# A change to a kernel

A Trainium2 kernel in raw Bass. Each change is traced through the code before it is run; then its result is given, and at the end why.

## The inputs

From the reference program:

~~~python
D_MODEL = 1024
BATCH = 1
SEQ = 256
DEPTH = 1
GRID_W = 64
CTX_LEN = 256
N_Q_HEADS = 8
N_KV_HEADS = 2
HEAD_DIM = 64
GROUP = N_Q_HEADS // N_KV_HEADS
ATTN_DIM = N_Q_HEADS * HEAD_DIM
KV_DIM = N_KV_HEADS * HEAD_DIM
CONV_DIM = D_MODEL - ATTN_DIM
MIX_DIM = ATTN_DIM + CONV_DIM
CONV_K = 3
OFF_K = ATTN_DIM
OFF_V = OFF_K + KV_DIM
OFF_B = OFF_V + KV_DIM
OFF_C = OFF_B + CONV_DIM
OFF_U = OFF_C + CONV_DIM
MIX_IN_DIM = OFF_U + CONV_DIM
D_FF = 2816
N_MOD = 9
ROPE_THETA = 10000.0
Q_BLOCK = 128
ATTN_SCALE = HEAD_DIM ** -0.5
EPS = 1e-6
A_GROUPS = 4
A_GROUP_DIM = 128
A_WIDTH = A_GROUPS * A_GROUP_DIM
CHUNK = 128
N_HEADS = 4
HEAD_DIM_2 = 128
B_WIDTH = N_HEADS * HEAD_DIM_2
KV_LATENT = 256
ROT_DIM = HEAD_DIM_2 // 4
IDX_HEADS = 4
IDX_DIM = 64
IDX_ROT = IDX_DIM // 4
TOPK_MAX = 256
ROPE_THETA_2 = 500000.0
N_BRANCHES = 2
PEER_HEADS = 8
PEER_KEY_DIM = 256
PEER_HALF = PEER_KEY_DIM // 2
N_KEYS = 128
N_EXPERTS = N_KEYS * N_KEYS
PEER_TOPK = 16
PEER_BLOCK = 128
def setup_inputs(seed=0):
    out = dict(first_inputs(seed))
    for name, value in second_inputs(seed + 1).items():
        if name != "x":
            out[name + "_2"] = value
    return out
def setup_inputs(seed=0):
    import zlib
    import numpy as np
    out = dict(_drawn_inputs(seed))
    spreads = {}
    factors = {'norm_ffn1': 3.909,
     'q_norm': 5.591,
     'k_norm': 5.942,
     'attn_out_norm': 3.184,
     'conv_out_norm': 3.26,
     'norm_ffn2': 3.898,
     'norm1_g_2': 2.845,
     'v_norm_g_2': 26.821,
     'v_norm_b_2': 25.757,
     'kv_norm_g_2': 8.0,
     'q_norm_g_2': 8.0,
     'k_norm_g_2': 8.0,
     'norm2_g_2': 37.784,
     'spatial_b_2': 3.754}
    for name, (base, spread) in spreads.items():
        noise = np.random.default_rng([zlib.crc32(name.encode()), seed]).standard_normal(out[name].shape)
        drawn = base * np.exp(spread * noise) if base else spread * noise
        out[name] = __import__('jax').numpy.asarray(drawn.astype(out[name].dtype))
    for name, factor in factors.items():
        out[name] = (out[name] * factor).astype(out[name].dtype)
    return out
~~~

## The kernel

This version passes the check below. Parts that the changes do not touch are left out, as marked.

~~~python
from contextlib import ExitStack
import numpy as np
import concourse.bass as bass
from concourse import mybir
F32 = mybir.dt.float32
U32 = mybir.dt.uint32
I32 = mybir.dt.int32
ALU = mybir.AluOpType
ACT = mybir.ActivationFunctionType
AX = mybir.AxisListType.X
EPS = 1e-6
BIG = 1e30
NS = 8
NSP = 4
# ... lines 15 to 23 left out
KC = {}
KCN = 0
for _n, _w in [("ident", 128), ("ones", 128), ("blk", 128), ("perm1", 128), ("perm2", 128), ("perm3", 128),
               ("cos1", 256), ("sin1", 256), ("cap", 512), ("iota", 16), ("inv2", 1), ("inv3", 1)]:
    KC[_n] = (KCN, KCN + _w)
    KCN += _w
class Queue:
    def __init__(self, sem):
        self.sem, self.count, self.items, self.seen = sem, 0, [], {}
    def wait(self, *tokens):
        for t in tokens:
            if t is None:
                continue
            if isinstance(t, list):
                self.wait(*t)
                continue
            sem, value = t
            if self.seen.get(sem.name, 0) >= value:
                continue
            self.seen[sem.name] = value
            self.items.append(lambda e, s=sem, v=value: e.wait_ge(s, v))
    def do(self, fn, *tokens):
        self.wait(*tokens)
        self.count += 1
        self.items.append(lambda e: fn(e).then_inc(self.sem, 1))
        return (self.sem, self.count)
    def quiet(self, fn, *tokens):
        self.wait(*tokens)
        self.items.append(fn)
    def dma(self, dst, src, sem, *tokens):
        self.wait(*tokens)
        self.items.append(lambda e: e.dma_start(dst, src).then_inc(sem, 16))
# ... lines 56 to 58 left out
def program(nc, T, out, dbg=None):
    ctx = ExitStack()
    with ctx:
        def sb(name, shape, dt=F32):
            return ctx.enter_context(nc.sbuf_tensor(name, shape, dt))
        def sem(name):
            return ctx.enter_context(nc.semaphore(name))
        pe, dv, ac, po, sp = (Queue(sem("q_" + n)) for n in ("pe", "dve", "act", "pool", "sp"))
        psum = [ctx.enter_context(nc.psum_tensor(f"ps{i}", [128, 512], F32)) for i in range(8)]
        ring = sb("ring", [128, NS, 1024])
# ... lines 69 to 71 left out
        WF, HF, AA = (sb(n, [128, w]) for n, w in (("WF", 8192), ("HF", 8192), ("AF", 11264)))
        WS = WR[:, :].rearrange("p (s h c) -> p s h c", s=NSP, h=2)
        Hs = HR[:, :].rearrange("p (h k t) -> p h k t", h=2, k=8)
        XT = sb("XT", [128, 8, 512])
        AB = sb("AB", [128, 6144])
        F = sb("F", [128, 3, 512])
        cv = sb("cv", [128, CVN])
        kc = sb("kc", [128, KCN])
# ... lines 80 to 85 stand in the diff
        sg = sb("sg", [128, 2, 512])
        small = sb("small", [128, 64])
        def C(n):
            return cv[:, CV[n][0]:CV[n][1]]
        def K(n):
            return kc[:, KC[n][0]:KC[n][1]]
        free = {i: None for i in range(8)}
        turn = [0, [0, 1, 2, 3, 4, 5]]
        held = set()
        def bank():
            while True:
                b = turn[1][turn[0] % len(turn[1])]
                turn[0] += 1
                if b not in held:
                    return b
        s_w = [sem(f"w{i}") for i in range(NS)]
        s_hi, s_lo = sem("s_hi"), sem("s_lo")
        raw_free = []
        ws_free = []
        hooks = []
        def fetch(src, n_cols, *first):
            n = len(raw_free)
            dst = ring[:, n % NS, 0:n_cols]
            sp.dma(dst, src, s_w[n % NS], raw_free[n - NS] if n >= NS else None, *first)
            raw_free.append(None)
            return dst, (s_w[n % NS], 16 * (n // NS + 1)), n
        def load(src, nk, nc_):
            dst, t, n = fetch(src, nk * nc_)
            return dst.rearrange("p (k c) -> p k c", k=nk), t, n
        def load_split(src, nk, nc_):
            cols = nk * nc_
            dst, (ws, wv), n = fetch(src, cols)
            m = len(hooks)
            hook = ([], [])
            hooks.append(hook)
            ac.items.append(lambda e: [f(e) for f in hook[0]])
            dv.items.append(lambda e: [f(e) for f in hook[1]])
            at = hooks[max(0, m - AHEAD)]
            hi, lo = WS[:, m % NSP, 0, 0:cols], WS[:, m % NSP, 1, 0:cols]
            gone = ws_free[m - NSP] if m >= NSP else None
            at[0].append(lambda e: e.wait_ge(ws, wv))
            if gone:
                at[0].append(lambda e: e.wait_ge(*gone))
            at[0].append(lambda e: e.copy(hi, dst).then_inc(s_hi, 1))
            at[1].append(lambda e: e.wait_ge(s_hi, m + 1))
            at[1].append(lambda e: e.tensor_tensor(lo, dst, hi.bitcast(F32), ALU.subtract).then_inc(s_lo, 1))
            raw_free[n] = (s_lo, m + 1)
            ws_free.append(None)
            return [v.rearrange("p (k c) -> p k c", k=nk) for v in (hi, lo)], (s_lo, m + 1), m
        def mm3(o, l, r, first, last, *tokens, mark=False):
            for i, (a, b_) in enumerate(((0, 0), (0, 1), (1, 0))):
# ... lines 137 to 141 left out
        def group(o, pairs, *tokens):
            n = len(pairs)
            for i, (l, r) in enumerate(pairs):
                f = (lambda e, l=l, r=r, i=i: e.matmul(o, l, r, start=(i == 0), stop=(i == n - 1)))
                if i == n - 1:
                    t = pe.do(f, *tokens)
                else:
                    pe.quiet(f, *tokens)
            return t
# ... lines 151 to 154 left out
            return t
        def parts(dst, src, *tokens):
            t = dv.do(lambda e: e.tensor_copy(dst[0], src), *tokens)
            return dv.do(lambda e: e.tensor_tensor(dst[1], src, dst[0].bitcast(F32), ALU.subtract), t)
        def Hp(k, a, b_):
            return (Hs[:, 0, k, a:b_], Hs[:, 1, k, a:b_])
        s_c = sem("s_c")
        ncst = [0]
# ... lines 163 to 184 stand in the diff
                if i == 72:
# ... lines 186 to 233 stand in the diff
                if mul is None:
                    t1 = dv.do(lambda e: e.tensor_scalar(r, src, inv, EPS, ALU.mult, ALU.add), self.t)
                    free[self.b] = t1
                else:
                    t1 = dv.do(lambda e: e.scalar_tensor_tensor(out=r, in0=src, scalar=inv, in1=mul[0],
                                                                op0=ALU.mult, op1=ALU.mult), self.t, mul[1])
                    free[self.b] = t1
                    t1 = dv.do(lambda e: e.tensor_scalar(r, r, EPS, None, ALU.add), t1)
                t2 = dv.do(lambda e: e.reciprocal(r, r), t1)
                t3 = ac.do(lambda e: e.activation(r, r, ACT.Sqrt), t2)
                return r, t3
        def rms(srcs, N, inv, toks, lhs="ones"):
            a = Squares(N, len(srcs), lhs)
            for s, t in zip(srcs, toks):
                a.add(s, t)
            return a.root(inv)
        ft = [None, None, None]
        nf = [0]
        def modulated(gain, ishift, N, toks, ht_free, root=None):
# ... lines 253 to 262 stand in the diff
            def rest(k, f, td):
                done.append(parts(Hp(k, 0, N), F[:, f, 0:N], td, ht_free))
                ft[f] = done[-1]
            for k in range(8):
                f = nf[0] % 3
                nf[0] += 1
                for s in range(N // 256):
                    a = slice(256 * s, 256 * s + 256)
                    td = dv.do(lambda e, k=k, s=s, a=a, f=f: e.scalar_tensor_tensor(
                        out=F[:, f, a], in0=XT[:, k, a], scalar=co[:, k, s:s + 1], in1=r[:, a],
                        op0=ALU.mult, op1=ALU.mult), tc, tr, toks[k], ft[f])
                    td = ac.do(lambda e, k=k, s=s, a=a, f=f: e.activation(
                        F[:, f, a], F[:, f, a], ACT.Identity, bias=sh[:, k, s:s + 1]), td)
                if late:
                    rest(*late)
                late = (k, f, td)
            rest(*late)
            return done
        def scaled(gain, srcs, N, toks, rr, dst, *ws):
            r, tr = rr
            return [dv.do(lambda e, k=k: e.scalar_tensor_tensor(
                out=dst(k), in0=srcs[k], scalar=C(gain)[:, k:k + 1], in1=r, op0=ALU.mult, op1=ALU.mult),
                tr, toks[k], *ws) for k in range(len(srcs))]
        def plain(gain, srcs, N, toks, inv, dst, *ws, lhs="ones"):
            return scaled(gain, srcs, N, toks, rms(srcs, N, inv, toks, lhs), dst, *ws)
        def scaled_parts(gain, srcs, N, toks, rr, dst, *ws):
            r, tr = rr
            done = []
            for k in range(len(srcs)):
                f = nf[0] % 3
                nf[0] += 1
                td = dv.do(lambda e, k=k, f=f: e.scalar_tensor_tensor(
                    out=F[:, f, 0:N], in0=srcs[k], scalar=C(gain)[:, k:k + 1], in1=r, op0=ALU.mult,
                    op1=ALU.mult), tr, toks[k], ft[f])
                done.append(parts(dst(k), F[:, f, 0:N], td, *ws))
                ft[f] = done[-1]
            return done
        def project(wsrc, rhs, N, toks, *ws):
            b = bank()
            nk = len(rhs)
            at = 0
            while at < nk:
                n = min(8, nk - at)
                (wh, wl), tw, m = load_split(wsrc[:, at * 128:(at + n) * 128], n, 128)
                for k in range(n):
                    i = at + k
                    t = mm3(psum[b][:, 0:N], (wh[:, k, :], wl[:, k, :]), rhs[i], i == 0, i == nk - 1,
                            tw, free[b], toks[i], *ws, mark=(k == n - 1))
                ws_free[m] = t
                at += n
# ... lines 313 to 319 stand in the diff
            tm, new = None, [None] * 8
            for rn, js in enumerate(rounds):
                at = []
                for i, j in enumerate(js):
                    b1, t1 = project(T[win][j], [Hp(k, 0, N) for k in range(8)], N, h)
                    b2, t2 = project(T[win][22 + j], [Hp(k, 0, N) for k in range(8)], N, h)
                    q = j % 2
                    ta = ac.do(lambda e, q=q, b1=b1: e.activation(sg[:, q, 0:N], psum[b1][:, 0:N], ACT.Silu),
                               t1, sgt[q])
                    free[b1] = ta
                    td = dv.do(lambda e, q=q, b2=b2: e.tensor_tensor(
                        sg[:, q, 0:N], sg[:, q, 0:N], psum[b2][:, 0:N], ALU.mult), ta, t2)
                    free[b2] = td
                    sgt[q] = td = parts((Ar[:, 0, i, :], Ar[:, 1, i, :]), sg[:, q, 0:N], td, act_free)
                    at.append(td)
                    ada_tiles(more[0])
# ... lines 336 to 343 stand in the diff
                    for s in range(N // 256):
                        a = slice(256 * s, 256 * s + 256)
                        td = dv.do(lambda e, d=d, s=s, a=a, b=b: e.scalar_tensor_tensor(
                            out=XT[:, d, a], in0=psum[b][:, a], scalar=m2h[:, d, s:s + 1], in1=XT[:, d, a],
                            op0=ALU.mult, op1=ALU.add), t, tm, new[d])
                    free[b] = td
                    new[d] = td
                    ada_tiles(more[1])
                    if after and rn == len(rounds) - 1:
                        after(d, td)
                act_free = t
            return new, t
        def copy_out(eng, dst, b, src, *tokens):
            if eng is ac:
                t = ac.do(lambda e: e.copy(dst, src), *tokens)
            else:
                t = dv.do(lambda e: e.tensor_copy(dst, src), *tokens)
            free[b] = t
            return t
        dumps = []
        def dump(name, ap, *toks):
            if dbg is not None and name in dbg:
                dumps.append((dbg[name], ap))
                s = sem("dbg_" + name)
# ... lines 368 to 377 stand in the diff
                    acc[:] = [Squares(N, 8) for _ in range(n_acc)]
                acc[0].add(XT[:, d, 0:N], td)
# ... lines 380 to 386 stand in the diff
        def fill(n=1):
            for _ in range(n):
                if todo:
                    todo.pop(0)()
        def together(*gens, each=1):
            gens = list(gens)
            while gens:
                for g in list(gens):
                    try:
                        next(g)
# ... lines 397 to 402 stand in the diff
        gb = AA[:, 2560:3584].rearrange("p (j t) -> p j t", j=4)
        gc = AA[:, 3584:4608].rearrange("p (j t) -> p j t", j=4)
        pz = AA[:, 4608:4608 + 4 * 258].rearrange("p (j t) -> p j t", j=4)
        cs = AA[:, 5640:6664].rearrange("p (j t) -> p j t", j=4)
        aT = AA[:, 6664:7688].rearrange("p (j t) -> p j t", j=4)
        tmp_at = [AA[:, 7688:8200].rearrange("p (j t) -> p j t", j=2)]
        Pb = AA[:, 8200:10248].rearrange("p (j s) -> p j s", j=4)
        PT = AB[:, 0:2048].rearrange("p (j k q) -> p j k q", j=2, k=2 * 2)
        def MX(k):
            return Hp(k, 256, 512)
        aa_free = t_pe
        tok = {}
        H256 = [Hp(k, 0, 256) for k in range(8)]
        H512 = [Hp(k, 0, 512) for k in range(8)]
        def natural(src, dst, ntok, h):
            (wh, wl), tw, m = load_split(src, 8, 128)
            b = bank()
            for i in range(ntok):
                t = group3(psum[b][:, 128 * i:128 * i + 128],
                           [Hp(k, 128 * i, 128 * i + 128) for k in range(8)],
                           [(wh[:, k, :], wl[:, k, :]) for k in range(8)], tw, free[b], h)
            ws_free[m] = t
            return b, t
        for j in range(4):
            b, t = project(T["mi"][j], H256, 256, h)
            tok["q", j] = copy_out(ac, qT[:, j, :], b, psum[b][:, 0:256], t, aa_free)
        for j in range(2):
            b, t = project(T["mi"][4 + j], H512, 512, h)
            tok["k", j] = copy_out(ac, kT[:, j, :], b, psum[b][:, :], t, aa_free)
        b, t = natural(T["mi"][6], None, 4, h)
        tok["v"] = copy_out(ac, vN.rearrange("p j d -> p (j d)"), b, psum[b][:, :], t, aa_free)
        hx_free = t
        tz = po.do(lambda e: e.memset(AA[:, 4608:4608 + 4 * 258], 0.0), aa_free)
        def conv_tile(j, which):
            def f():
                b, t = project(T["mi"][7 + j + 4 * which], H256, 256, h)
                tok["ht"] = t
                if which == 0:
                    tok["gb", j] = copy_out(ac, gb[:, j, :], b, psum[b][:, 0:256], t, aa_free)
                elif which == 1:
                    tok["gc", j] = copy_out(ac, gc[:, j, :], b, psum[b][:, 0:256], t, aa_free)
                else:
                    free[b] = tok["p", j] = dv.do(lambda e: e.tensor_tensor(
                        pz[:, j, 1:257], gc[:, j, :], psum[b][:, 0:256], ALU.mult), t, tok["gc", j], tz)
            return f
# ... lines 448 to 459 stand in the diff
            return dv.do(lambda e: e.tensor_tensor(dst, dst, tmp[:, ti, :], ALU.add), t2)
        def head_norm(key, X, gain, N, inv, lhs, rot, ti):
            a = Squares(N, 1, lhs)
            a.add(X, tok[key])
            yield
            rr = a.root(inv)
            yield
            (t,) = scaled(gain, [X], N, [tok[key]], rr, lambda k: X)
# ... lines 468 to 470 left out
        rot1 = ("perm1", K("cos1"), K("sin1"))
# ... lines 472 to 474 left out
                 head_norm(("k", 1), kT[:, 1, :], "kn", 512, 1.0 / 64, "blk", rot1, 1))
        def softmax_rows(Sap, Pap, n, scale, *toks):
            c = 4 * (n % 8)
            m, nm, su, ri = (small[:, c + i:c + i + 1] for i in range(4))
            t1 = dv.do(lambda e: e.reduce_max(m, Sap, AX), *toks)
            t2 = dv.do(lambda e: e.tensor_scalar(nm, m, -scale, None, ALU.mult), t1)
            t3 = ac.do(lambda e: e.activation(Pap, Sap, ACT.Exp, bias=nm, scale=scale, accum_out=su), t2, *toks)
            t4 = dv.do(lambda e: e.reciprocal(ri, su), t3)
# ... lines 483 to 489 stand in the diff
            state = {}
            def front(n):
                hd, i = items[n]
                q = n_sm[0] % 4
                state[n] = (q, score(hd, i, P_[:, q, :], n_sm[0], p_use[q]))
                n_sm[0] += 1
            def back(n):
                hd, i = items[n]
                q, tp = state[n]
                b = bank()
                for k in range(nk):
                    t = pe.do(lambda e, k=k: e.transpose(
                        psum[b][:, 128 * k:128 * k + 128], P_[:, q, 128 * k:128 * k + 128], K("ident")),
                        tp, free[b])
                p_use[q] = t
                state["c", hd, i] = copy_out(
                    ac, PT_[:, hd % 2, :, 128 * i:128 * i + 128], b,
                    psum[b][:, 0:128 * nk].rearrange("p (k q) -> p k q", k=nk), t, pt_use[hd % 2])
            def pv(hd):
                pt_use[hd % 2] = values(hd, [state["c", hd, 0], state["c", hd, 1]])
                finish(hd, pt_use[hd % 2])
# ... lines 511 to 521 left out
        def score1(hd, i, P_, n, pu):
            o, j, kv = 64 * (hd % 2), hd // 2, hd // 4
            b = bank()
# ... lines 525 to 527 left out
            tp, rd = softmax_rows(psum[b][:, :], P_, n, 0.125, t, pu, aa_free)
            free[b] = rd
            return tp
        bo = [None]
        def values1(hd, ts):
            o, kv = 64 * (hd % 2), hd // 4
            if hd % 2 == 0:
                bo[0] = bank()
                held.add(bo[0])
            b = bo[0]
            return group(psum[b][o:o + 64, 0:256],
                         [(vN[:, k, 64 * kv:64 * kv + 64], PT[:, hd % 2, k, :]) for k in range(4)],
                         ts, tok["v"], free[b])
        def finish1(hd, t):
            if hd % 2:
                b = bo[0]
                held.discard(b)
                tok["a", hd // 2] = copy_out(ac, aT[:, hd // 2, :], b, psum[b][:, 0:256], t)
# ... lines 546 to 548 left out
        cvw = C("conv")
        def conv(j):
# ... lines 551 to 553 left out
            for i in (1, 2):
                t = dv.do(lambda e, i=i: e.scalar_tensor_tensor(
                    out=cs[:, j, :], in0=pz[:, j, i:i + 256], scalar=cvw[:, 3 * j + i:3 * j + i + 1],
                    in1=cs[:, j, :], op0=ALU.mult, op1=ALU.add), t)
# ... lines 558 to 561 left out
        def convs():
            for j in range(4):
                while ("gb", j) not in tok:
# ... lines 565 to 567 left out
        while todo:
            fill(1)
        a1, a2 = Squares(256, 4), Squares(256, 4)
        for j in range(4):
            a2.add(cs[:, j, :], tok["c", j])
        r2 = a2.root(1.0 / 512)
        for j in range(4):
            a1.add(aT[:, j, :], tok["a", j])
        cb = scaled_parts("con", [cs[:, j, :] for j in range(4)], 256, [tok["c", j] for j in range(4)], r2,
                          lambda k: MX(4 + k), hx_free)
# ... lines 578 to 585 stand in the diff
            b, t = project(T["mo"][d], [MX(4 + k) for k in range(4)] + [MX(k) for k in range(4)], 256, cb + ca)
            free[b] = td = dv.do(lambda e, d=d, b=b: e.scalar_tensor_tensor(
                out=XT[:, d, 0:256], in0=psum[b][:, 0:256], scalar=M[:, 40 + d, 0:1], in1=XT[:, d, 0:256],
# ... lines 589 to 600 stand in the diff
        rb = acc[1].root(1.0 / 1024, (rsq, t))
        ft[0] = t
        xs = [XT[:, k, 0:256] for k in range(8)]
        x = scaled("g_fin", xs, 256, x, ra, lambda k: XT[:, k, 0:256])
        nf[0] = 0
        ft[0] = x[7]
        dump("x3", XT[:, :, :], x)
        h = scaled_parts("g_n1", xs, 256, x, rb, lambda k: Hp(k, 0, 256), t_pe)
# ... lines 609 to 625 left out
        PT2 = AB[:, 0:1024].rearrange("p (j k q) -> p j k q", j=2, k=2)
        rt = AB[:, 2048:3328].rearrange("p (j t) -> p j t", j=5)
        ang = AB[:, 3584:3840]
        posf = AB[:, 3840:4096]
        gt = sgx = XT[:, :, 256:512]
        ya_p = [(Hs[:, 0, k, 256:512], Hs[:, 1, k, 256:512]) for k in range(4)]
        yb_p = [(Hs[:, 0, 4 + k, 256:512], Hs[:, 1, 4 + k, 256:512]) for k in range(4)]
        aa_free = t_pe
# ... lines 634 to 640 left out
        def tables():
            t0 = dv.do(lambda e: e.tensor_copy(posf, posi), c2_in)
            for i, inv in enumerate(("inv3", "inv2")):
                o = 2 - 2 * i
                sn, cn, nn = rt[:, o, :], rt[:, o + 1, :], rt[:, 4, :]
                t1 = dv.do(lambda e, inv=inv: e.tensor_scalar(ang, posf, K(inv), None, ALU.mult), t0, c_in)
                t1 = dv.do(lambda e, nn=nn: e.tensor_scalar(nn, ang, 1.0 / TWO_PI, MAGIC, ALU.mult, ALU.add), t1)
                t1 = dv.do(lambda e, nn=nn: e.tensor_scalar(nn, nn, MAGIC, None, ALU.subtract), t1)
                for cc in (C1, C2, C3):
                    t1 = dv.do(lambda e, nn=nn, cc=cc: e.scalar_tensor_tensor(
                        out=ang, in0=nn, scalar=-cc, in1=ang, op0=ALU.mult, op1=ALU.add), t1)
# ... lines 652 to 660 left out
        def proj2(key, n, dst, func=None):
# ... lines 662 to 685 left out
        wp, tw, m = load_split(T["w2w"], 8, 4)
# ... lines 687 to 700 left out
        def choose(i):
            t = None
            for hd in range(4):
                o = 64 * (hd % 2)
                b = bank()
                tp = pe.do(lambda e, b=b, o=o, hd=hd: e.matmul(
                    psum[b][:, 0:256], qi[o:o + 64, hd // 2, 128 * i:128 * i + 128], ki[o:o + 64, :],
                    start=True, stop=True), tok["qi", hd // 2], tok["ki"], free[b])
                ta = free[b] = ac.do(lambda e, b=b, hd=hd: e.activation(
# ... lines 710 to 720 left out
            src = scr[:, i, :]
            for r in range(8):
                t = dv.do(lambda e, r=r, src=src: e.max(mx[:, i, 8 * r:8 * r + 8], src), t)
                if r < 7:
                    t = dv.do(lambda e, r=r, src=src: e.match_replace(
                        wk[:, i, :], mx[:, i, 8 * r:8 * r + 8], src, -3e38), t)
                    src = wk[:, i, :]
# ... lines 728 to 742 left out
        def keys():
# ... lines 744 to 753 left out
            wk_, tw, s = load(T["wuk"][0], 2, 128)
# ... lines 755 to 802 left out
        def gated(c):
            while ("u", 3) not in tok:
                fill(1)
            s_ = st[:, 8 * c:8 * c + 8]
# ... lines 807 to 819 left out
            for g in range(4):
                tp = pe.do(lambda e, g=g: e.matmul(
# ... lines 822 to 839 left out
        tm = []
# ... lines 841 to 865 left out
        s_k = sem("s_k")
# ... lines 867 to 880 left out
        turn[1] = [0, 1, 2, 3]
        turn[0] = 0
# ... lines 883 to 895 left out
        idx = AB[:, 4096:4352].bitcast(U32).rearrange("p (a b) -> p a b", a=2)
# ... lines 897 to 929 left out
        def route(t_, hd):
# ... lines 931 to 935 left out
            for p in range(2):
                j = 2 * hd + p
                tp = pe.do(lambda e, p=p, j=j: e.matmul(
# ... lines 939 to 942 left out
            for p in range(2):
                s_ = sub[:, u, 128 * p:128 * p + 128]
# ... lines 945 to 951 left out
            c_ = top[:, 1, :].unsqueeze(1).broadcast_to([128, 16, 16])
# ... lines 953 to 975 left out
            tok["idx", t_, hd] = dv.do(lambda e: e.tensor_copy(idx[:, t_, 16 * hd:16 * hd + 16], isel[:, 0, :]), t)
# ... lines 977 to 990 left out
        late = [turned(yN, xs, x2, t_, half_) for t_ in range(2) for half_ in range(2)]
# ... lines 992 to 1017 left out
        s_g = [sem(f"g{i}") for i in range(NB)]
        g_use = {}
        order = list(range(NB))
        def gather(tab, t_, k):
            n = order.pop(0)
            buf, start = gbuf[n]
            cnt, before = g_use.get(n, (0, None))
            po.wait(tok["wq_all"] if start == "wq" else start, before, tok["idx", t_, k // 16])
# ... lines 1026 to 1035 left out
        def second(p):
# ... lines 1037 to 1040 left out
            for k in range(nk):
                g_, ta, n = vs[k]
                q = nd[0] % 8
                nd[0] += 1
                td = ac.do(lambda e, q=q, k=k: e.activation(
                    D[:, q, :], K("ident"), ACT.Copy, scale=av[:, t_, k0 + k:k0 + k + 1]), t, d_use[q], ft)
                first, last = k0 + k == 0, k0 + k == 127
                for half_ in range(2):
# ... lines 1049 to 1051 left out
                    if half_:
                        tp = pe.do(f, td, ta, free[ab], free[ab + 1])
# ... lines 1054 to 1058 left out
        s_out = sem("s_out")
# ... lines 1060 to 1068 left out
        while n < 256:
# ... lines 1070 to 1076 left out
            for k in range(nk):
                g_, ta, nb = us[k]
# ... lines 1079 to 1082 left out
            if pend is not None:
                tp = second(pend)
# ... lines 1085 to 1093 left out
        sp.wait((s_out, 64))
# ... lines 1095 to 1110 left out
def constants():
# ... lines 1112 to 1135 left out
    inv = np.power(f(10000.0), (-np.arange(16, dtype=f) / f(16)).astype(f)).astype(f)
    a = np.concatenate([(t // 64).astype(f)[:, None] * inv, (t % 64).astype(f)[:, None] * inv], 1).astype(f)
    a = np.repeat(a.T, 2, axis=0)
# ... lines 1139 to 1142 left out
    for i in range(2):
        k[:, KC["cap"][0] + 256 * i:KC["cap"][0] + 256 * i + 256] = np.where(
            np.arange(256)[None, :] <= (q + 128 * i)[:, None], f(3e38), f(-BIG))
    put("iota", np.arange(16)[None, :])
    for n, rot, base in (("inv2", 32, [0]), ("inv3", 16, [0, 64])):
        half = rot // 2
        v = np.power(f(500000.0), (-np.arange(half, dtype=f) * f(2.0) / f(rot)).astype(f)).astype(f)
        col = np.zeros(128, f)
        for o in base:
            col[o:o + half] = v
            col[o + half:o + rot] = v
        put(n, col[:, None])
    return k
def tiles(w, nc=128):
    kk, n = w.shape
    return np.ascontiguousarray(
        w.reshape(kk // 128, 128, n // nc, nc).transpose(2, 1, 0, 3).reshape(n // nc, 128, -1))
def layout(i):
    def cols(v):
        v = np.asarray(v)
        return v.reshape(-1, 128).T
# ... lines 1164 to 1168 left out
    c2 = np.stack([cols(i["c"][0]), cols(i["c_ctx"])], 2).reshape(128, 16)
    cw = i["conv_w"][0].reshape(3, 4, 128).transpose(2, 1, 0).reshape(128, 12)
    vec = {
        "c2": c2, "b_ada": cols(i["b_ada"][0]), "g_ffn1": cols(i["norm_ffn1"][0]),
        "g_mix": cols(i["norm_mix"][0]), "g_ffn2": cols(i["norm_ffn2"][0]), "g_fin": cols(i["final_norm"]),
        "g_n1": cols(i["norm1_g_2"][0]), "g_n2": cols(i["norm2_g_2"][0]),
        "qn": np.tile(i["q_norm"][0], 2)[:, None], "kn": np.tile(i["k_norm"][0], 2)[:, None],
        "conv": cw, "aon": cols(i["attn_out_norm"][0]), "con": cols(i["conv_out_norm"][0]),
        "kvn": cols(i["kv_norm_g_2"][0]), "qn2": cols(i["q_norm_g_2"][0]), "kn2": cols(i["k_norm_g_2"][0]),
    }
    cvec = np.concatenate([vec[n] for n in CV], 1)
    xc = np.concatenate([i["x"][0], i["ctx"][0]], 0).T.reshape(8, 128, 512).transpose(1, 0, 2)
    sk = i["peer_subkeys_2"][0].reshape(16, 128, 128).transpose(2, 0, 1)
    return {
        "cvec": cvec, "kcst": constants(), "xT": xc,
# ... lines 1184 to 1190 stand in the diff
        "wuk": tiles(i["w_uk_2"][0]), "wuv": tiles(i["w_uv_2"][0]),
        "wa": tiles(i["w_a_out_2"][0]), "wb": tiles(i["w_b_out_2"][0]), "wo": tiles(i["w_o_2"][0]),
        "wq": tiles(i["peer_wq_2"][0]),
        "sk": sk.reshape(128, 8, 2, 128),
        "pu": i["peer_u_2"][0], "pv": i["peer_v_2"][0],
    }
DBG = {}
def kernel(**inputs):
# ... lines 1199 to 1202 left out
    arrays, T = {}, {}
    for name, a in lay.items():
        a = np.ascontiguousarray(a)
        arrays[f"in_{name}"] = a
        T[name] = nc.dram_tensor(f"in_{name}", a.shape, mybir.dt.from_np(a.dtype), kind="ExternalInput").ap()
    out = nc.dram_tensor("out_0", (256, 1024), F32, kind="ExternalOutput").ap()
    dbg = {n: nc.dram_tensor("dbg_" + n, s, d, kind="ExternalOutput").ap() for n, (s, d) in DBG.items()}
    program(nc, T, out, dbg)
    r = _run(nc, [arrays], core_ids=[0])
    return r.results[0]["out_0"].reshape(1, 256, 1024)
~~~

## The check

Each version is built for the chip and then run in the instruction-level simulator with its race detector on. The run must end, and the outputs must be finite and agree with the reference within bounds. A version can fail by a data race, a semaphore race, a deadlock, NaN or inf, wrong values, a read of memory that it has not written, or a refusal by the build. The simulator fills memory that was never written with NaN and refuses most reads of bytes that still belong to an earlier tile.

## Change 1, to the kernel above

~~~diff
--- before.py
+++ after.py
@@ -80,6 +80,7 @@
         sqf = sb("sq", [128, 1024])
         Rf = sb("R", [128, 1024])
         M = sb("M", [128, 72, 2])
+        Mr = sb("Mr", [128, 72, 2])
         co = sb("co", [128, 8, 2])
         sc2 = sb("sc2", [128, 16])
         m2h = sb("m2h", [128, 8, 2])
@@ -163,22 +164,51 @@
         def const(dst, src):
             sp.dma(dst, src, s_c)
             ncst[0] += 16
+        s_x = [sem("s_x0"), sem("s_x1")]
+        s_sb = sem("s_sb")
         const(cv[:, :], T["cvec"])
-        const(kc[:, :], T["kcst"])
+        const(K("ones"), T["kcst"][:, KC["ones"][0]:KC["ones"][1]])
         c_in = (s_c, 32)
+        sbc = AB[:, 0:2048].rearrange("p (s k) -> p s k", s=2)
+        junk = AB[:, 2048:3072]
+        for i, n in enumerate(("c", "cctx")):
+            sp.dma(sbc[:, i, :], T[n].partition_broadcast(128), s_sb)
+        for k in range(0, 8, 4):
+            sp.dma(XT[:, k:k + 4, :], T["xT"][:, k:k + 4, :], s_x[k // 4])
+        x_in = [(s_x[0], 16), (s_x[1], 16)]
         s_c2 = sem("s_c2")
+        s_c3 = sem("s_c3")
+        k_in = (s_c3, 32)
+        def const_rest():
+            sp.dma(kc[:, 0:KC["ones"][0]], T["kcst"][:, 0:KC["ones"][0]], s_c3)
+            sp.dma(kc[:, KC["ones"][1]:KCN], T["kcst"][:, KC["ones"][1]:KCN], s_c3)
+            for i, n in enumerate(("vg", "vb", "bs")):
+                sp.dma(bc[:, i, :], T[n].partition_broadcast(128), s_c2)
+            sp.dma(wsp, T["wsp"], s_c2)
+            sp.dma(posi, T["pos"].partition_broadcast(128), s_c2)
         bc = AB[:, 4096:5632].rearrange("p (i c) -> p i c", i=3)
-        for i, n in enumerate(("vg", "vb", "bs")):
-            sp.dma(bc[:, i, :], T[n].partition_broadcast(128), s_c2)
         wsp = AB[:, 5632:6144]
-        sp.dma(wsp, T["wsp"], s_c2)
         posi = AB[:, 3328:3584].bitcast(I32)
-        sp.dma(posi, T["pos"].partition_broadcast(128), s_c2)
         c2_in = (s_c2, 80)
         t_sc = ac.do(lambda e: e.activation(sc2[:, :], C("c2"), ACT.Silu), c_in)
+        t_sb = ac.do(lambda e: e.activation(AB[:, 0:2048], AB[:, 0:2048], ACT.Silu), (s_sb, 32))
         scv = sc2[:, :].rearrange("p (k s) -> p k s", k=8)
         m_tok = {}
-        ada = [0]
+        ada = [2 * 8]
+        BA = C("b_ada")
+        def ada_dve(idx, j):
+            i = 8 * idx + j
+            n = 2 if idx < 5 else 1
+            dst, tw, s_ = fetch(T["w_adaT"][i], 1024)
+            for q in range(n):
+                o = dst if q == n - 1 else junk
+                t = dv.do(lambda e, q=q, o=o: e.tensor_tensor_reduce(
+                    o, dst, sbc[:, q, :], 1.0, 0.0, ALU.mult, ALU.add, Mr[:, i, q:q + 1]), tw, t_sb,
+                    t_junk[0] if o is junk else None)
+                if o is junk:
+                    t_junk[0] = t
+            raw_free[s_] = t
+            return t
         def ada_tiles(n):
             for _ in range(n):
                 i = ada[0]
@@ -186,48 +216,76 @@
                     return
                 ada[0] += 1
                 idx, j = divmod(i, 8)
-                b = 6 + idx % 2
-                w, tw, s = load(T["w_ada"][i], 8, 128)
-                t = group(psum[b][:, 2 * j:2 * j + 2], [(w[:, k, :], scv[:, k, :]) for k in range(8)],
-                          tw, t_sc, free[b])
-                raw_free[s] = t
+                t = ada_dve(idx, j)
                 if j == 7:
-                    bb = C("b_ada")[:, 8 * idx:8 * idx + 8].unsqueeze(2).broadcast_to([128, 8, 2])
-                    m_tok[idx] = free[b] = dv.do(lambda e, b=b, idx=idx, bb=bb: e.tensor_tensor(
-                        M[:, 8 * idx:8 * idx + 8, :], psum[b][:, 0:16].rearrange("p (k s) -> p k s", s=2),
-                        bb, ALU.add), t, c_in)
+                    n_ = 2 if idx < 5 else 1
+                    bb = BA[:, 8 * idx:8 * idx + 8].unsqueeze(2).broadcast_to([128, 8, n_])
+                    m_tok[idx] = tok_ada[0] = dv.do(lambda e, idx=idx, n_=n_, bb=bb: e.tensor_tensor(
+                        M[:, 8 * idx:8 * idx + 8, 0:n_], Mr[:, 8 * idx:8 * idx + 8, 0:n_], bb, ALU.add), t, c_in)
+        tok_ada = [None]
+        t_junk = [None]
+        def ada_pe(j):
+            b = 6 + j % 2
+            for q, idx in enumerate((1, 0)):
+                w, tw, s_ = load(T["w_ada"][8 * idx + j], 8, 128)
+                raw_free[s_] = t = group(psum[b][:, 2 * q:2 * q + 2],
+                                         [(w[:, k, :], scv[:, k, :]) for k in range(8)], tw, t_sc, free[b])
+            for q, idx in enumerate((1, 0)):
+                free[b] = dv.do(lambda e, q=q, idx=idx: e.tensor_scalar(
+                    M[:, 8 * idx + j, :], psum[b][:, 2 * q:2 * q + 2], BA[:, 8 * idx + j:8 * idx + j + 1], None,
+                    ALU.add), t, c_in)
+            return free[b]
+        def ada_pair(j):
+            for idx in (1, 0):
+                t = ada_dve(idx, j)
+                t = dv.do(lambda e, idx=idx: e.tensor_scalar(
+                    M[:, 8 * idx + j, :], Mr[:, 8 * idx + j, :], BA[:, 8 * idx + j:8 * idx + j + 1], None,
+                    ALU.add), t, c_in)
+            return t
         sqt = [None] * 4
         nsq = [0]
         nR = [0]
+        kept = set()
         def half(n, N):
             w = N // 256
-            n[0] += n[0] % w
-            q = n[0] % 4
-            n[0] += w
-            return q, w
+            while True:
+                n[0] += n[0] % w
+                q = n[0] % 4
+                n[0] += w
+                if n is nR or not kept.intersection(range(q, q + w)):
+                    return q, w
         class Squares:
             def __init__(self, N, n, lhs="ones"):
-                self.N, self.n, self.lhs, self.i, self.b, self.late = N, n, lhs, 0, bank(), []
-                held.add(self.b)
-            def add(self, src, tok_, scale=1.0):
-                q, w = half(nsq, self.N)
-                buf = sqf[:, 256 * q:256 * (q + w)]
-                ta = ac.do(lambda e: e.activation(buf, src, ACT.Square, scale=scale), tok_, sqt[q:q + w], c_in)
+                self.N, self.n, self.lhs, self.i = N, n, lhs, 0
+            def add(self, src, tok_, scale=1.0, via=None, gone=None):
+                N = self.N
+                if self.i == 0:
+                    self.q, self.w = half(nsq, N)
+                    kept.update(range(self.q, self.q + self.w))
+                    self.sum = sqf[:, 256 * self.q:256 * (self.q + self.w)]
+                    self.ta = ac.do(lambda e: e.activation(self.sum, src, ACT.Square, scale=scale), tok_,
+                                    sqt[self.q:self.q + self.w], c_in)
+                else:
+                    if via is None:
+                        q, w = half(nsq, N)
+                        via, gone = sqf[:, 256 * q:256 * (q + w)], sqt[q:q + w]
+                    else:
+                        q = None
+                    ta = ac.do(lambda e: e.activation(via, src, ACT.Square, scale=scale), tok_, gone, c_in)
+                    self.ta = po.do(lambda e: e.tensor_tensor(self.sum, self.sum, via, ALU.add), ta, self.ta)
+                    if q is not None:
+                        sqt[q:q + w] = [self.ta] * w
+                self.i += 1
+                return self.ta
+            def flush(self):
+                self.b = b = bank()
+                self.t = pe.do(lambda e: e.matmul(psum[b][:, 0:self.N], K(self.lhs), self.sum, start=True,
+                                                  stop=True), self.ta, free[b], c_in, self.lhs != "ones" and k_in or None)
+                sqt[self.q:self.q + self.w] = [self.t] * self.w
+                kept.difference_update(range(self.q, self.q + self.w))
+            def root(self, inv, mul=None):
+                assert self.i == self.n
                 self.flush()
-                self.late = [(q, w, buf, ta)]
-            def flush(self):
-                for q, w, buf, ta in self.late:
-                    i, b, N = self.i, self.b, self.N
-                    self.i += 1
-                    self.t = pe.do(
-                        lambda e, i=i: e.matmul(psum[b][:, 0:N], K(self.lhs), buf, start=(i == 0),
-                                                stop=(i == self.n - 1)), ta, free[b], c_in)
-                    sqt[q:q + w] = [self.t] * w
-                self.late = []
-            def root(self, inv, mul=None):
-                self.flush()
-                assert self.i == self.n
-                held.discard(self.b)
                 q, w = half(nR, self.N)
                 r = Rf[:, 256 * q:256 * (q + w)]
                 src = psum[self.b][:, 0:self.N]
@@ -253,10 +311,11 @@
             for i in (ishift, ishift + 1):
                 while i not in m_tok:
                     ada_tiles(1)
+            ns = N // 256
             sh, scl = M[:, 8 * ishift:8 * ishift + 8, :], M[:, 8 * ishift + 8:8 * ishift + 16, :]
             tc = dv.do(lambda e: e.scalar_tensor_tensor(
-                out=co[:, :, :], in0=scl, scalar=1.0,
-                in1=C(gain).unsqueeze(2).broadcast_to([128, 8, 2]), op0=ALU.add, op1=ALU.mult),
+                out=co[:, :, 0:ns], in0=scl[:, :, 0:ns], scalar=1.0,
+                in1=C(gain).unsqueeze(2).broadcast_to([128, 8, ns]), op0=ALU.add, op1=ALU.mult),
                 m_tok[ishift + 1], m_tok[ishift], c_in)
             r, tr = root() if root else rms([XT[:, k, 0:N] for k in range(8)], N, 1.0 / 1024, toks)
             done, late = [], None
@@ -313,7 +372,7 @@
             return b, t
         sgt = [None, None]
         def ffn(win, wout, N, gain, im, toks, act_free, ht_free, more=(0, 0), root=None, after=None):
-            h = modulated(gain, im, N, toks, ht_free, root)
+            h = root if isinstance(root, list) else modulated(gain, im, N, toks, ht_free, root)
             rounds = [range(0, 22)] if N == 256 else [range(0, 11), range(11, 22)]
             nj = len(rounds[0])
             Ar = AR[:, :].rearrange("p (h k t) -> p h k t", h=2, k=nj)
@@ -336,8 +395,9 @@
                 while im + 2 not in m_tok:
                     ada_tiles(1)
                 if tm is None:
-                    tm = dv.do(lambda e: e.tensor_scalar(m2h[:, :, :], M[:, 8 * im + 16:8 * im + 24, :], 0.5, None,
-                                                         ALU.mult), m_tok[im + 2])
+                    ns = N // 256
+                    tm = dv.do(lambda e: e.tensor_scalar(
+                        m2h[:, :, 0:ns], M[:, 8 * im + 16:8 * im + 24, 0:ns], 0.5, None, ALU.mult), m_tok[im + 2])
                 for d in range(8):
                     b, t = project(T[wout][d][:, 128 * js[0]:128 * js[0] + 128 * nj],
                                    [(Ar[:, 0, k, :], Ar[:, 1, k, :]) for k in range(nj)], N, at)
@@ -368,10 +428,46 @@
                 po.dma(dbg[name], ap, s, *toks)
                 for q_ in (dv, ac):
                     q_.wait((s, 16))
-        s_x = sem("s_x")
-        sp.dma(XT[:, :, :], T["xT"], s_x)
-        x_in = (s_x, 16)
         acc = []
+        a = Squares(512, 8)
+        for k in range(8):
+            f = k % 3
+            ta = a.add(XT[:, k, :], x_in[k // 4], via=F[:, f, :], gone=ft[f])
+            ft[f] = ta if k else None
+        h1 = [None] * 8
+        pend_ = []
+        def first_h(j, tm):
+            t = dv.do(lambda e: e.scalar_tensor_tensor(
+                out=co[:, j, :], in0=M[:, 8 + j, :], scalar=1.0, in1=C("g_ffn1")[:, j:j + 1].broadcast_to([128, 2]),
+                op0=ALU.add, op1=ALU.mult), tm)
+            f = nf[0] % 3
+            nf[0] += 1
+            for s in range(2):
+                c_ = slice(256 * s, 256 * s + 256)
+                td = dv.do(lambda e, s=s, c_=c_: e.scalar_tensor_tensor(
+                    out=F[:, f, c_], in0=XT[:, j, c_], scalar=co[:, j, s:s + 1], in1=r1_[:, c_],
+                    op0=ALU.mult, op1=ALU.mult), t, tr1, ft[f])
+                td = ac.do(lambda e, s=s, c_=c_: e.activation(
+                    F[:, f, c_], F[:, f, c_], ACT.Identity, bias=M[:, j, s:s + 1]), td)
+            if pend_:
+                rest_(*pend_.pop())
+            pend_.append((j, f, td))
+        def rest_(j, f, td):
+            h1[j] = ft[f] = parts(Hp(j, 0, 512), F[:, f, :], td)
+        td5 = ada_pair(5)
+        td6 = ada_pair(6)
+        r1_, tr1 = a.root(1.0 / 1024)
+        tp = [ada_pe(0)]
+        td7 = ada_pair(7)
+        for j, tm in ((0, tp[0]), (5, td5), (6, td6)):
+            first_h(j, tm)
+        for j in range(1, 5):
+            tp.append(ada_pe(j))
+            first_h(j, tp[j])
+            if j == 2:
+                first_h(7, td7)
+        rest_(*pend_.pop())
+        const_rest()
         def follow(N, n_acc=1):
             def f(d, td):
                 if d == 0:
@@ -380,7 +476,9 @@
                 if n_acc == 2:
                     acc[1].add(XT[:, d, 0:N], td, scale=C("g_fin")[:, d:d + 1])
             return f
-        x, t_pe = ffn("f1i", "f1o", 512, "g_ffn1", 0, [x_in] * 8, None, None, more=(1, 1), after=follow(512))
+        x, t_pe = ffn("f1i", "f1o", 512, "g_ffn1", 0, [x_in] * 8, None, None, more=(2, 1), root=h1,
+                      after=follow(512))
+        assert ada[0] == 72
         dump("x1", XT[:, :, :], x)
         h = modulated("g_mix", 3, 512, x, t_pe, root=lambda: acc[0].root(1.0 / 1024))
         todo = []
@@ -397,6 +495,7 @@
                     except StopIteration:
                         gens.remove(g)
                 fill(each)
+        turn[1] = [0, 1, 2, 3, 4, 5, 6, 7]
         qT = AA[:, 0:1024].rearrange("p (j t) -> p j t", j=4)
         kT = AA[:, 1024:2048].rearrange("p (j t) -> p j t", j=2)
         vN = AA[:, 2048:2560].rearrange("p (j d) -> p j d", j=4)
@@ -448,12 +547,10 @@
         for j in range(4):
             for which in (1, 2, 0):
                 todo.append(conv_tile(j, which))
-            todo.append(lambda: ada_tiles(2))
-            todo.append(lambda: ada_tiles(2))
         def rope(dst, src, tin, perm, cos, sin, ti, *ws):
             b = bank()
             tmp = tmp_at[0]
-            tp = pe.do(lambda e: e.matmul(psum[b][:, 0:256], K(perm), src, start=True, stop=True), tin, free[b])
+            tp = pe.do(lambda e: e.matmul(psum[b][:, 0:256], K(perm), src, start=True, stop=True), tin, free[b], k_in)
             t1 = dv.do(lambda e: e.tensor_tensor(tmp[:, ti, :], psum[b][:, 0:256], sin, ALU.mult), tp, *ws)
             free[b] = t1
             t2 = dv.do(lambda e: e.tensor_tensor(dst, src, cos, ALU.mult), tp, t1)
@@ -483,7 +580,7 @@
             t5 = dv.do(lambda e: e.tensor_scalar(Pap, Pap, ri, None, ALU.mult), t4)
             return t5, t3
         p_use = [None] * 4
-        pt_use = [None, None]
+        pt_use = [tok_ada[0], tok_ada[0]]
         n_sm = [0]
         def attention(heads, score, nk, P_, PT_, values, finish):
             items = [(hd, i) for hd in heads for i in range(2)]
@@ -578,8 +675,6 @@
         r1 = a1.root(1.0 / 512)
         ca = scaled_parts("aon", [aT[:, j, :] for j in range(4)], 256, [tok["a", j] for j in range(4)], r1,
                           lambda k: MX(k), hx_free)
-        while 5 not in m_tok:
-            ada_tiles(1)
         nx = []
         fol = follow(256)
         for d in range(8):
@@ -589,12 +684,9 @@
                 op0=ALU.mult, op1=ALU.add), t, m_tok[5])
             nx.append(td)
             fol(d, td)
-            ada_tiles(1)
         dump("x2", XT[:, :, :], nx)
-        x, t_pe = ffn("f2i", "f2o", 256, "g_ffn2", 6, nx, t, tok["ht"], more=(1, 1),
+        x, t_pe = ffn("f2i", "f2o", 256, "g_ffn2", 6, nx, t, tok["ht"],
                       root=lambda: acc[0].root(1.0 / 1024), after=follow(256, 2))
-        assert ada[0] == 72
-        turn[1] = [0, 1, 2, 3, 4, 5, 6, 7]
         ra = acc[0].root(1.0 / 1024)
         rsq = F[:, 0, 0:256]
         t = dv.do(lambda e: e.tensor_tensor(rsq, ra[0], ra[0], ALU.mult), ra[1], ft[0])
@@ -1184,7 +1276,8 @@
         "vg": i["v_norm_g_2"][0], "vb": i["v_norm_b_2"][0], "bs": i["spatial_b_2"][0].reshape(512),
         "wsp": i["spatial_w_2"][0].transpose(2, 0, 1).reshape(128, 512),
         "pos": i["positions_2"][0],
-        "w_ada": tiles(i["w_ada"][0]), "f1i": tiles(i["w_ffn1_in"][0]), "f1o": tiles(i["w_ffn1_out"][0]),
+        "w_ada": tiles(i["w_ada"][0][:, :2048]),
+        "w_adaT": i["w_ada"][0].T.reshape(72, 128, 1024), "c": i["c"][0], "cctx": i["c_ctx"], "f1i": tiles(i["w_ffn1_in"][0]), "f1o": tiles(i["w_ffn1_out"][0]),
         "mi": tiles(mi), "mo": tiles(np.concatenate([i["w_mix_out"][0][512:], i["w_mix_out"][0][:512]])),
         "f2i": tiles(i["w_ffn2_in"][0]), "f2o": tiles(i["w_ffn2_out"][0]),
         "w2": tiles(w2r), "w2w": tiles(w2[:, 2112:2116], 4)[0],
~~~

### Trace

1. The hunks, in order.
- Allocation: adds `Mr` [128,72,2].
- Constants: `kc` is split. `ones` counts on `s_c`, the rest on `s_c3` in `const_rest()`. `sbc` is AB[0:2048], `junk` is AB[2048:3072], and x arrives on `s_x0` and `s_x1`.
- `ada_dve`, `ada_tiles`, `ada_pe`, `ada_pair`: modulation moves to DVE, apart from ten PE tiles in banks 6 and 7.
- `half`, `kept`, `Squares`: squares are summed on Pool, then one matmul runs in `flush`.
- `modulated` and `ffn`: `co` and `m2h` narrow to `ns` columns, and `root` may be a list.
- Startup: `first_h` and `rest_` fill H; `more=(2,1)`; `assert ada[0] == 72` moves up.
- Later: eight banks are used after FFN1, ada fills are removed, `rope` waits `k_in`, and `pt_use` starts from `tok_ada[0]`.
- Layout: `w_ada` is cut to 2048 columns; `w_adaT`, `c` and `cctx` are new.

2. Space. Words per partition: ring, WF, HF 24576; AF 11264; XT 4096; AB 6144; F 1536; kc 1810; cv 162; sq and R 2048; M and Mr 288; co, sc2, m2h 48; sg 1024; small 64. The sum is 53060 words, or 212240 bytes. The Trainium skill gives about 208 KiB usable. The slack is about 600 bytes, and padding cv and kc to 32 bytes takes 48. The printed allocations fit. Lines 69 to 71 are left out, so any storage there is unseen.

3. Input semaphores. `s_c` receives cv and ones, 32, which is `c_in`. `s_sb` receives two DMAs and is waited at 32. Each `s_x` receives one and is waited at 16. `s_c3` receives two, and `k_in` is 32. `s_c2` receives 3+1+1 = 5, and `c2_in` is 80. Every wait asks for the full total of its DMAs, so the skill's warning on partial counts does not bite.

4. Is any kc part read before `const_rest` lands? `flush` adds `k_in` when `lhs != "ones"`, and `rope`'s PE matmul waits it. The sin and cos reads on DVE wait `tp`. `back` reads ident on PE after the q and k norms, which already waited `k_in` there. The printed readers are closed.

5. Modulation values. `w_ada[0].T.reshape(72,128,1024)` gives tile i the output columns 128i..128i+127 on partitions, with natural k order along the row. `sbc[:, q, :]` holds silu(c) for q=0 and silu(c_ctx) for q=1, in natural order, waited by `t_sb`. The products sum into `Mr[:, i, q]`, and the bias column is `8*idx+j`. This equals the old matmul. `c_ctx` enters `cols` without an index as `c[0]` does, consistent with a 1024-vector.

6. `ada_dve` hazards. For i=16, n=2: q=0 reads `dst` and writes `junk` after `t_junk[0]`; q=1 reads `dst` and writes it in place. Can q=1 overwrite what q=0 still reads? Both are on DVE. The skill calls its queue strict FIFO and says the next op does not start before the pipe empties, while its stale-read warning concerns read after write. Neither op reads the other's output. The `Mr` cells differ, and the junk write-after-write has its wait. `raw_free[s_] = t` is the last op, so the refill follows both. The bias add waits `t` of j=7, and DVE counts are in order.

7. Operand legality. `tensor_tensor_reduce` takes three [128,1024] fp32 SBUF operands starting at partition 0, two immediates, two ALU ops and a [128,1] accumulator. Quadrants agree, so the skill's two-input hang does not apply. The Pool add touches only `sqf` and `F`, never PSUM.

8. Tile count. `ada` starts at 16, so 56 are needed. Round 0 takes 22+8=30, round 1's up part 22 more (52), and the first four `d` take 4. `ada[0]` reaches 72. idx 2 is complete within round 0's 22. idx 0 and 1 get no `m_tok`, but `ffn` skips `modulated` when `root` is a list.

9. Column width. idx 5 to 8 write only column 0. Readers: `M[:, 40+d, 0:1]`, for N=256 `ns`=1 in `co` and `m2h`, and the bias `sh[:, k, s:s+1]` with s=0. The mix modulation at N=512 reads idx 3 and 4, where n=2. No unwritten column is read.

10. Deadlock through the split hooks. Split m runs at hook m-AHEAD, and its fetch needs `raw_free` from 8 fetches back, which may now be a DVE token. In the up loop the fetches run S S A A. For split m at fetch n, the preceding A at n-1 waits the A at n-9, appended before hook m-4. Down-loop fetches run S S A, with more splits in a window of eight. At startup 16 fetches precede hook 0, and their DVE and PE users are all queued before it. An AHEAD up to 4 closes no cycle; its line is left out, and NSP=4 split slots suggest no more.

11. Startup squares. k=0: `half` gives q=0, kept {0,1}, sum is sqf[0:512]. k=1 squares into F1, and Pool adds after `ta` and the old `self.ta`. k=3 uses F0 with no earlier user. k=4 waits `ft[1]`; k=7 uses F1. Final `ft` entries are the Pool tokens of k=6, 7, 5, waited by `first_h` before DVE writes F. XT readers on DVE come behind `tr1`, and ACT waited both x semaphores before it.

12. `first_h` order is 0,5,6,1,2,7,3,4 with f=0,1,2,0,1,2,0,1. Before j=1 reuses f=0, `rest_(0,...)` ran inside `first_h(5)` and set `ft[0]`. The last `rest_` fills `h1[4]`. Each `td` is the last ACT op on its F slot. `tm` covers both M columns: `ada_pair` ends on idx 0, and `ada_pe` returns the last DVE add.

13. Banks 6 and 7. In `ada_pe` the first group writes columns 0:2 and finishes. The second group's start flag clears bits only, not data (the Trainium skill's PSUM page). DVE reads after the second group's `t`; j+2 waits `free[b]`. The general rotation then was 0 to 5. After FFN1, users of 6 and 7 wait the same `free`.

14. Could `half` loop forever at build? 512-wide FFN1: two slots kept, two left. FFN2 with two sums: two kept of four. `a2.root` precedes `a1.add`. A 512-wide k norm keeps two slots but needs no via slot with n=1. The exact `together` calls for q are left out; the two `tmp` slots suggest pairs. `sqt` of a via slot becomes the Pool token, and of the sum slot the PE token.

15. AB reuse. PT takes AB[0:2048] by ACT copies in attention; `pt_use` begins as `tok_ada[0]`, the final DVE bias add, after every `sbc` read. rt overlaps `junk`, but `tables` runs far later behind DVE's own waits. `co` and `m2h` rewrites for FFN2 carry old `m_tok` values, yet DVE has meanwhile waited on itself in `parts`, after the earlier reads.

16. In-place `scaled("g_fin")` overwrites XT that ACT squared for `acc[1]`. `rb = acc[1].root(...)` comes first; its DVE op waits PE, which waits Pool and ACT. That closes it.

17. No fault is met. The riskiest new access is the in-place DVE write of the ring tile after the unsynchronised q=0 read; `raw_free[s_] = t` orders the refill. Residual risks are the thin SBUF margin and the unseen lines. The forecast is a pass.

Verdict before the run: it passes the check (chance of passing: 77 in 100).

### Result

The version passed the check.

## Why change 1 passed

A near version failed with a data race:

~~~text
RaceCondition: Single-core race (core 0)
WRITE(AB) without proper synchronization with prior op WRITE(AB) which is DVE instruction #1, but this WRITE is only synchronized with DVE instructions through #0.
Prior Instruction I-7599 : DVE TENSOR_TENSOR_REDUCE wait:S[q_act]>=2 out=[dt.float32@AB_set+2048:[[6144, 128], [1, 1024]], dt.float32@Mr_set+26:[[144, 128], [1, 1]]] in=[dt.float32@ring_set:[[8192, 128], [1, 1024]], dt.float32@AB_set:[[6144, 128], [1, 1024]], 0, 1] isa_opcode=174 verify=True op_name=TENSOR_TENSOR_REDUCE rd1_en=True subdim=0 shape=CustomDveShape.TTSS imm2=0.0 row=1 perf_max=0 stateful=False 
[cut]
~~~

From that version to this one:

~~~diff
--- before.py
+++ after.py
@@ -202,6 +202,10 @@
             dst, tw, s_ = fetch(T["w_adaT"][i], 1024)
             for q in range(n):
-                t = dv.do(lambda e, q=q: e.tensor_tensor_reduce(
-                    junk, dst, sbc[:, q, :], 1.0, 0.0, ALU.mult, ALU.add, Mr[:, i, q:q + 1]), tw, t_sb)
+                o = dst if q == n - 1 else junk
+                t = dv.do(lambda e, q=q, o=o: e.tensor_tensor_reduce(
+                    o, dst, sbc[:, q, :], 1.0, 0.0, ALU.mult, ALU.add, Mr[:, i, q:q + 1]), tw, t_sb,
+                    t_junk[0] if o is junk else None)
+                if o is junk:
+                    t_junk[0] = t
             raw_free[s_] = t
             return t
@@ -220,4 +224,5 @@
                         M[:, 8 * idx:8 * idx + 8, 0:n_], Mr[:, 8 * idx:8 * idx + 8, 0:n_], bb, ALU.add), t, c_in)
         tok_ada = [None]
+        t_junk = [None]
         def ada_pe(j):
             b = 6 + j % 2
~~~

The change could most easily have broken at `junk`, the AB[2048:3072] scratch output that nobody reads. In the near version every `tensor_tensor_reduce` in `ada_dve` wrote it, waiting only on `tw` and `t_sb`. The message names the prior write: `AB_set+2048`, 1024 elements, with accumulator `Mr_set+26`. Since 26 = 2·13 + 0, that is i = 13, q = 0, the first reduction of `ada_pair(5)`. The later write is not named; it is likely q = 1 of the same tile, whose waits had already been met.

Here `o = dst if q == n - 1 else junk` leaves `junk` to q = 0 of two-column tiles. `t_junk[0] if o is junk else None` makes each such write wait for the previous one's completion. The last reduction overwrites the ring tile instead. `raw_free[s_] = t` takes that last token, so the refill DMA follows both reductions.

The deciding rule comes from the message: the checker wants a wait between two DVE writes of the same bytes, program order not being enough. The q = 1 write over bytes that q = 0 only reads has no wait, and the checker accepted it. What the near version does on a chip is not run.

The trace in hindsight. The forecast was right, and step 6 decided it: "the junk write-after-write has its wait".

Step 6 also contains a false statement: "says the next op does not start before the pipe empties". The Trainium skill adds that a next op that is not held starts earlier. Here q = 1 starts in the same quadrants and emits no wait, so it is not held. A drained pipe does not carry the write-after-read.

Step 4's "The printed readers are closed" skipped `K(inv)` in `tables`, which waits only `c_in` and `t0`; DVE is ordered after `k_in` through earlier PE tokens.

Steps 2, 10 and 14 rested on left-out lines: other storage, `AHEAD`, and the `together` calls. The pass settles those doubts for the build and the simulator.

To carry over. When reductions write a throwaway output, check that output for write-after-write between consecutive instructions of the same engine. When it moves onto an input tile, check that the refill waits for the last reader and writer.
